# A change to a kernel

A Trainium2 kernel in raw Bass. Each change is traced through the code before it is run; then its result is given, and at the end why.

## The inputs

From the reference program:

~~~python
D_MODEL = 1024
BATCH = 1
SEQ = 256
DEPTH = 1
CHUNK = 64
ATT_HEADS = 8
HEAD_DIM = 64
ATT_WIDTH = ATT_HEADS * HEAD_DIM
LRU_WIDTH = D_MODEL - ATT_WIDTH
LRU_BLOCKS = 8
LRU_BLOCK_DIM = LRU_WIDTH // LRU_BLOCKS
CONV_WIDTH = 4
LRU_C = 8.0
Q_BLOCK = 128
N_GROUPS = 4
EXPERTS_PER_GROUP = 8
TOP_K_INNER = 2
D_EXPERT = 256
RMS_EPS = 1e-6
IN_SIZES = (ATT_WIDTH, ATT_WIDTH, ATT_WIDTH, ATT_HEADS, LRU_WIDTH, LRU_WIDTH)
IN_COLS = sum(IN_SIZES)
DEPTH_2 = 4
N_MIXERS = 3
D_FF = 2816
NORM_EPS = 1e-6
HALF_STEP = 0.5
ML_HEADS = 4
ML_DQK = D_MODEL // 8
ML_DV = D_MODEL // 4
ML_CHUNK = 64
ML_CONV = 4
ML_GATE_CAP = 15.0
ML_IN = 2 * ML_HEADS * ML_DQK + 2 * ML_HEADS * ML_DV + 2 * ML_HEADS
RW_HEAD = 64
RW_HEADS = D_MODEL // RW_HEAD
RW_LORA_W = 64
RW_LORA_A = 64
RW_LORA_G = 128
RW_LN_EPS = 64e-5
RT_HEADS = 4
RT_DK = D_MODEL // RT_HEADS
RT_DV = 2 * RT_DK
RT_CHUNK = 128
RT_ROPE_BASE = 10000.0
RT_IN = 2 * RT_HEADS * RT_DK + 2 * RT_HEADS * RT_DV
F32 = jnp.float32
def setup_inputs(seed=0):
    out = dict(first_inputs(seed))
    for name, value in second_inputs(seed + 1).items():
        if name != "x":
            out[name + "_2"] = value
    return out
def setup_inputs(seed=0):
    import zlib
    import numpy as np
    out = dict(_drawn_inputs(seed))
    spreads = {}
    factors = {'b_a': 8.0, 'b_x': 4.278, 'b_group': 2.821}
    for name, (base, spread) in spreads.items():
        noise = np.random.default_rng([zlib.crc32(name.encode()), seed]).standard_normal(out[name].shape)
        drawn = base * np.exp(spread * noise) if base else spread * noise
        out[name] = jnp.asarray(drawn.astype(out[name].dtype))
    for name, factor in factors.items():
        out[name] = (out[name] * factor).astype(out[name].dtype)
    return out
~~~

## The kernel

This version passes the check below. Parts that the changes do not touch are left out, as marked.

~~~python
from contextlib import ExitStack
import concourse.bass as bass
import numpy as np
from concourse import mybir
F32, F32R, I32 = mybir.dt.float32, mybir.dt.float32r, mybir.dt.int32
ACT, ALU = mybir.ActivationFunctionType, mybir.AluOpType
AX = mybir.AxisListType.X
P, T, D = 128, 256, 1024
KT, TT = D // P, T // P
RING, BANKS = 3, 4
PW = 256
EPS = 1e-6
# ... lines 13 to 22 left out
RW_HEADS, RW_N, RW_CHUNK = 16, 64, 64
# ... lines 24 to 55 left out
    for level in range(6):
# ... lines 57 to 91 left out
        self.end = "load"
# ... lines 93 to 99 left out
        if self.end in ("plain", "norm"):
# ... lines 101 to 106 left out
        self.end = "ready"
# ... lines 108 to 112 left out
        self.end, self.times, self.late, self.home = kind, times, [self.p - 2, self.p - 1], home
# ... lines 114 to 121 left out
def block_kernel(nc, d, out, consts, decays):
    ctx = ExitStack()
    with ctx:
        def sem(name):
            return ctx.enter_context(nc.semaphore(name))
# ... lines 127 to 133 left out
        X = sb("X", [P, TT, D])
# ... lines 135 to 139 left out
        raw = sb("raw", [P, RING, KT * PW])
        w_hi = sb("w_hi", [P, RING, KT * PW], F32R)
        w_lo = sb("w_lo", [P, RING, KT * PW], F32R)
# ... lines 143 to 165 left out
        def layout(prefix, *specs, at=None):
            a = work0 if at is None else at
            made = []
            for name, shape, *dt in specs:
                made.append(nc.alloc_sbuf_tensor_at(f"{prefix}_{name}", shape, dt[0] if dt else F32, offset=a))
                a += -(-int(np.prod(shape[1:])) * 4 // 32) * 32
            assert a <= nc.sbuf_usable_end, (prefix, a, nc.sbuf_usable_end)
            return made
        homes = {}
        def home_of(at):
            if at not in homes:
# ... lines 177 to 184 stand in the diff
        tensor_done = sem("tensor_done")
        evacuated = [sem(f"evacuated{i}") for i in range(BANKS)]
        acc_done = sem("acc_done")
        acc_scaled = sem("acc_scaled")
        acc_summed = sem("acc_summed")
        acc_rstd = sem("acc_rstd")
# ... lines 191 to 226 left out
        def C(name, rows=P):
            a, n = CON[name]
            return con[0:rows, a:a + n]
# ... lines 230 to 232 left out
        ident = C("ident")
        def sp_panel(sp, p, slot, views):
            if not isinstance(p, int) or p >= RING:
                sp.wait_ge(lo_made, p - (RING - 1))
# ... lines 237 to 240 left out
        def col_view(slot, cols=PW, rows=P):
            return raw[0:rows, slot, 0:KT * cols].rearrange("p (k c) -> p k c", c=cols)
        def row_view(slot, rows=P, tiles=2):
            return raw[0:rows, slot, 0:tiles * D].rearrange("p (k c) -> p k c", c=D)
        def act_split(act, slot, loads, used, size=KT * PW, rows=P):
# ... lines 246 to 248 left out
            act.activation(w_hi[0:rows, slot, 0:size], raw[0:rows, slot, 0:size], ACT.Copy).then_inc(hi_made, 1)
        def dve_split(dve, p, slot, size=KT * PW, rows=P):
            dve.wait_ge(hi_made, p + 1)
            dve.tensor_tensor(w_lo[0:rows, slot, 0:size], raw[0:rows, slot, 0:size],
                              w_hi[0:rows, slot, 0:size].bitcast(F32), ALU.subtract).then_inc(lo_made, 1)
# ... lines 254 to 267 left out
        def wait_evacuated(eng, n):
            eng.wait_ge(evacuated[n % BANKS], n // BANKS + 1)
# ... lines 270 to 293 left out
        def pe_columns_tok(pe, b, slot, hi=act_hi, lo=act_lo):
            for t in range(TT):
                for k in range(KT):
                    w, tok = slice(k * PW, k * PW + PW), slice(t * P, t * P + P)
# ... lines 298 to 300 left out
        def pe_narrow(pe, n, a, cols, tok, wait=None):
# ... lines 302 to 312 left out
        def pe_rows(pe, slot, k0, start, hi=mix_hi, lo=mix_lo):
            for k in range(2):
                for t in range(TT):
                    for half in range(2):
                        w, tok = slice(k * D + half * 512, k * D + half * 512 + 512), slice(t * P, t * P + P)
# ... lines 318 to 320 left out
        def pe_last_rows(pe, panels, ready, between=None):
            for t in range(TT):
                tok = slice(t * P, t * P + P)
# ... lines 324 to 344 left out
        def pe_project(pe, c, panels, columns, first=0, **more):
            for j in range(first, panels):
                p, n = c.p + j, c.n + j
                pe.wait_ge(lo_made, p + 1)
# ... lines 349 to 354 left out
        def act_high(act, c, t, scale, dst=act_hi):
# ... lines 356 to 365 left out
        def act_cross(act, c, g=None, dst=act_hi, low=True, late=True, home=None, deferred=False):
# ... lines 367 to 381 left out
            def spread(t):
                act.wait_ge(x_rstd, 2 * c.x_stats + t + 1)
                act.activation(diag[:, t, :], ident, ACT.Copy, scale=rstd[:, 2 + t:3 + t]).then_inc(diag_ready, 1)
# ... lines 385 to 393 left out
            if home is not None:
                q = c.late[0] + RING
                act.wait_ge(raw_loaded[q % RING], 16 * loads(q))
                act.activation(home_of(home)[0][:, :], raw[:, q % RING, :], ACT.Copy).then_inc(hi_made, 1)
# ... lines 398 to 433 left out
        def act_load(act, c, g):
            def spread(t):
                act.wait_ge(x_rstd, t + 1)
                act.activation(diag[:, t, :], ident, ACT.Copy, scale=rstd[:, 2 + t:3 + t]).then_inc(diag_ready, 1)
# ... lines 438 to 461 left out
        def dve_lower(dve, c, t, scale):
            for j in range(KT // 2):
                dve.wait_ge(norm_hi, 8 * c.norms + 4 * t + j + 1)
                for m in range(2):
                    k, tok = 2 * j + m, slice(t * P, t * P + P)
# ... lines 467 to 469 left out
        def dve_cross(dve, c, g=None, low=True, late=True, home=None, deferred=False):
# ... lines 471 to 498 left out
            def home_low():
                q = c.late[0] + RING
                dve.wait_ge(hi_made, q + 1)
                dve.tensor_tensor(home_of(home)[1][:, :], raw[:, q % RING, :], home_of(home)[0][:, :].bitcast(F32),
                                  ALU.subtract).then_inc(lo_made, 1)
# ... lines 504 to 551 left out
        def dve_load(dve, c, g):
            def lower(t):
                for j in range(KT // 2):
                    dve.wait_ge(norm_hi, 4 * t + max(j + 1, 4 * t * (j // 2)))
                    for k in (2 * j, 2 * j + 1):
                        tok = slice(t * P, t * P + P)
# ... lines 558 to 613 left out
        def pe_turn(pe, c, t, low=True, quarter=None, n=None):
# ... lines 615 to 617 left out
            for k in range(KT):
                if quarter is not None and k in (0, 2):
                    pe.wait_ge(x_quarter, quarter + 2 * t + k // 2 + 1)
                if k in (4, 6):
                    if t == 0:
                        pe_result_free(pe, n + k // 2)
                    elif low:
                        pe.wait_ge(normed, 8 * (c.lows - (quarter is not None)) + k // 2 + 1)
# ... lines 626 to 644 left out
            def wait(k):
                if k % 2 == 0:
                    pe.wait_ge(normed, 8 * (c.lows - 1) + 4 * t + k // 2 + 1)
            return wait
        def pe_half(pe, b, weights, t, wait=None, between=None):
            for k in range(KT):
# ... lines 651 to 654 left out
                w, tok = slice(k * PW, k * PW + PW), slice(t * P, t * P + P)
# ... lines 656 to 658 left out
        def pe_half_part(pe, b, weights, t, low):
            for k in range(KT):
                dst, w, tok = bank[b][:, t * PW:t * PW + PW], slice(k * PW, k * PW + PW), slice(t * P, t * P + P)
# ... lines 662 to 670 left out
        def pe_cross_raw(pe, c, home):
# ... lines 672 to 676 left out
            pe.wait_ge(lo_made, p + 1)
            pe_half(pe, n % BANKS, first, 0, after_norm(pe, c, 0))
            pe_result_free(pe, n + 1)
            pe.wait_ge(lo_made, p + 2)
# ... lines 681 to 686 left out
        def pe_load(pe, c):
# ... lines 688 to 696 left out
            for k in range(KT):
                pe.wait_ge(hi_made, p + 1)
                pe.wait_ge(norm_hi, k // 2 + 1)
                pe.matmul(dst, act_hi[:, k, 0:P], first[0][:, k * PW:k * PW + PW], start=k == 0, stop=False)
            pe.wait_ge(lo_made, p + 1)
# ... lines 702 to 708 left out
            pe.wait_ge(lo_made, p + 2)
# ... lines 710 to 714 left out
        def pe_cross_halves(pe, c, home=None):
# ... lines 716 to 723 left out
            pe.wait_ge(lo_made, p + 1)
# ... lines 725 to 730 left out
            if home is None:
                pe.wait_ge(lo_made, p + 2)
                pe_half(pe, (n + 1) % BANKS, second, 0)
            else:
                pe.wait_ge(hi_made, p + 2)
# ... lines 736 to 739 left out
                pe.wait_ge(lo_made, p + 2)
# ... lines 741 to 752 left out
        def sp_units(sp, c, units, gate, up, down):
            p0 = c.p
# ... lines 755 to 769 left out
        def pe_units(pe, c, units, between=None):
            p0, r0 = c.p, c.n
            def pair(p, off, u0, i, between=None):
                for j in range(2):
                    pe.wait_ge(lo_made, p + (j + 1))
                    for m in range(2):
                        r = r0 + 2 + 4 * u0 + 2 * j + m
                        pe.wait_ge(evacuated[r % BANKS], 2 * i + r // BANKS)
                        pe_wide(pe, r % BANKS, (p0 + off + j) % RING, m).then_inc(tensor_done, 1)
# ... lines 779 to 791 left out
            def down(p, off, i2, u_mod, start):
                pe.wait_ge(lo_made, p + 1)
# ... lines 794 to 796 left out
                pe_rows(pe, (p0 + off) % RING, 2 * u_mod, start).then_inc(tensor_done, 1)
# ... lines 798 to 812 left out
            def ready(i):
                pe.wait_ge(lo_made, p0 + tail + i)
# ... lines 815 to 817 left out
        def act_units(act, c, units):
            p0, r0, e0 = c.p, c.n, c.e
# ... lines 820 to 868 left out
        def dve_units(dve, c, units):
            p0, r0, hi0, e0 = c.p, c.n, c.hi, c.e
# ... lines 871 to 891 left out
            def low(h, u):
                dve.wait_ge(hi_done, u + (hi0 + 1))
                dve.tensor_tensor(mix_lo[:, 2 * h:2 * h + 2, :].rearrange("p a b -> p (a b)"), gated[:, h, :],
                                  mix_hi[:, 2 * h:2 * h + 2, :].rearrange("p a b -> p (a b)").bitcast(F32),
                                  ALU.subtract).then_inc(hidden_ready, 1)
# ... lines 897 to 903 left out
            dve.tensor_tensor(mix_lo[:, 0:2, :].rearrange("p a b -> p (a b)"), acc[0][:, :],
                              mix_hi[:, 0:2, :].rearrange("p a b -> p (a b)").bitcast(F32),
                              ALU.subtract).then_inc(hidden_ready, 1)
# ... lines 907 to 940 left out
        for name, (first, rows) in VEC.items():
# ... lines 942 to 967 left out
        def act_setup(act):
            act.dma_start(con[:, 0:P], consts[:, 0:P]).then_inc(ident_loaded, 16)
            act.dma_start(*vec_loads[0]).then_inc(mix_loaded, 16)
            for t in range(TT):
                act.dma_start(X[:, t, :], d["x"][0, t * P:t * P + P, :]).then_inc(x_loaded[t], 16)
# ... lines 973 to 991 left out
        class Steps:
            def __init__(self, name, steps):
                self.sem, self.at, self.size, self.count = sem(name), {k: i for i, k in enumerate(steps)}, len(steps), 0
            def done(self, ins, key, rep=0):
                assert self.count == rep * self.size + self.at[key], (key, self.count)
                self.count += 1
                ins.then_inc(self.sem, 1)
            def wait(self, eng, key, rep=0):
                eng.wait_ge(self.sem, rep * self.size + self.at[key] + 1)
# ... lines 1001 to 1085 left out
        def pe_att(pe, c):
# ... lines 1087 to 1095 left out
            def done(last):
                last.then_inc(tensor_done, 1)
            def project(x, j):
                p = c.p + A_PAN[x, j]
                pe.wait_ge(lo_made, p + 1)
# ... lines 1101 to 1185 left out
            def got(*key):
                act.wait_ge(tensor_done, E[key])
                return bank[N[key] % BANKS]
            def read(last, *key):
                last.then_inc(evacuated[N[key] % BANKS], 1)
# ... lines 1191 to 1205 left out
            def ahead(x, j):
                q = c.p + A_PAN[x, j] + RING
                act_split(act, q % RING, loads(q), E[x, j])
# ... lines 1209 to 1298 left out
            def read(last, *key):
                last.then_inc(evacuated[N[key] % BANKS], 1)
            def ahead(x, j):
                q = c.p + A_PAN[x, j] + RING
                dve_split(dve, q, q % RING)
# ... lines 1304 to 1491 left out
        def pe_moe(pe, c):
# ... lines 1493 to 1540 left out
            for j in range(4):
                b = result("share", j)
                for h in range(2):
                    e = 2 * j + h
                    for t in range(TT):
                        last = pe.matmul(b[:, h * T + t * P:h * T + t * P + P], combine[:, t, e:e + 1].to_broadcast([P, P]),
                                         ident, start=True, stop=True)
# ... lines 1548 to 1636 left out
            def got(*key):
                act.wait_ge(tensor_done, E[key])
                return bank[N[key] % BANKS] if key in N else None
# ... lines 1640 to 1647 left out
            def ahead(kind, u):
                split(MOE_PAN[kind, u] + RING, E[kind, u])
# ... lines 1650 to 1715 left out
        def dve_moe(dve, c):
# ... lines 1717 to 1731 left out
            def got(*key):
                dve.wait_ge(tensor_done, E[key])
                return bank[N[key] % BANKS] if key in N else None
            def read(last, *key):
                last.then_inc(evacuated[N[key] % BANKS], 1)
            def split(p):
# ... lines 1738 to 1740 left out
                dve.wait_ge(hi_made, p + 1)
                dve.tensor_tensor(w_lo[:, p % RING, :], moe_slab(p), w_hi[:, p % RING, :].bitcast(F32),
                                  ALU.subtract).then_inc(lo_made, 1)
            def ahead(kind, u):
                split(MOE_PAN[kind, u] + RING)
# ... lines 1746 to 1772 left out
            dve.tensor_tensor(e_all[:, :, :], inner[:, :, :], over(small[:, 2, :], TT, 8),
                              ALU.subtract).then_inc(router, 1)
# ... lines 1775 to 1840 left out
                    read(dve.tensor_tensor(gated[:, h, :], silu_out[:, h, :], b[:, :], ALU.mult), "U", u)
# ... lines 1842 to 1846 left out
            def hidden_lo(u):
                h = u % 2
                dve.wait_ge(hi_done, hi0 + u + 1)
                if u < DENSE:
                    dve.tensor_tensor(mix_lo[:, 2 * h:2 * h + 2, :].rearrange("p a b -> p (a b)"), gated[:, h, :],
                                      mix_hi[:, 2 * h:2 * h + 2, :].rearrange("p a b -> p (a b)").bitcast(F32),
                                      ALU.subtract).then_inc(hidden_ready, 1)
                else:
                    dve.tensor_tensor(mix_lo[:, 2 * h:2 * h + 2, 0:P], part[h][:, 0:2 * P].rearrange("p (a b) -> p a b", a=2),
                                      mix_hi[:, 2 * h:2 * h + 2, 0:P].bitcast(F32), ALU.subtract).then_inc(hidden_ready, 1)
            def outputs(u):
                r = u // PER_GROUP - 1
                for half in range(2):
                    cols = slice(half * 512, half * 512 + 512)
                    dve.wait_ge(out_hi, 2 * r + half + 1)
                    dve.tensor_tensor(moe_xlo[:, r, cols], outs[half][:, :], moe_xhi[:, r, cols].bitcast(F32),
                                      ALU.subtract).then_inc(out_lo, 1)
# ... lines 1864 to 1900 left out
        def pe_final(pe, c):
# ... lines 1902 to 1908 left out
            pe.wait_ge(lo_made, p + 1)
# ... lines 1910 to 1913 left out
            pe.wait_ge(lo_made, p + 2)
# ... lines 1915 to 2022 left out
        def pe_out_panels(pe, c, panels, ready, src):
            for j in range(panels - 2):
                pe.wait_ge(lo_made, c.p + j + 1)
# ... lines 2026 to 2028 left out
            def last_ready(i):
                pe.wait_ge(lo_made, c.p + panels - 1 + i)
# ... lines 2031 to 2067 left out
        def pe_ml(pe, c, r):
# ... lines 2069 to 2073 left out
            def done(last):
                last.then_inc(tensor_done, 1)
            def project(x, j):
                p = c.p + ML_PAN[x, j]
                pe.wait_ge(lo_made, p + 1)
# ... lines 2079 to 2167 left out
            def got(*key):
                act.wait_ge(tensor_done, E[key])
                return bank[N[key] % BANKS] if key in N else acc[key[1]]
            def read(last, *key):
                last.then_inc(evacuated[N[key] % BANKS], 1)
            def ahead(x, j):
                q = c.p + ML_PAN[x, j] + RING
                act_split(act, q % RING, loads(q), E[x, j])
# ... lines 2176 to 2250 left out
        def dve_ml(dve, c, r):
# ... lines 2252 to 2256 left out
            def got(*key):
                dve.wait_ge(tensor_done, E[key])
                return bank[N[key] % BANKS] if key in N else acc[key[1]]
            def read(last, *key):
                last.then_inc(evacuated[N[key] % BANKS], 1)
            def ahead(x, j):
                q = c.p + ML_PAN[x, j] + RING
                dve_split(dve, q, q % RING)
# ... lines 2265 to 2320 left out
            dve.nop().then_inc(evacuated[N["den",] % BANKS], 1)
# ... lines 2322 to 2327 left out
            def out(j):
# ... lines 2329 to 2335 left out
                dve.nop().then_inc(evacuated[N["turn", j] % BANKS], 1)
# ... lines 2337 to 2407 left out
        def pe_rt(pe, c):
# ... lines 2409 to 2413 left out
            def done(last):
                last.then_inc(tensor_done, 1)
            def project(x, j):
                p = c.p + RT_PAN[x, j]
                pe.wait_ge(lo_made, p + 1)
# ... lines 2419 to 2429 left out
            def retained(h):
                v = slice(h * RT_DV, (h + 1) * RT_DV)
                if h < 2:
                    rt_dve.wait(pe, f"S{2 * h + 1}")
# ... lines 2434 to 2541 left out
        def dve_rt(dve, c):
# ... lines 2543 to 2545 left out
            def ahead(x, j):
                q = c.p + RT_PAN[x, j] + RING
                dve_split(dve, q, q % RING)
# ... lines 2549 to 2584 left out
            def decayed(h):
                dve.wait_ge(tensor_done, E["S", h])
# ... lines 2587 to 2659 left out
                own_pool(pool.tensor_scalar(rt_rs[:, two], rt_ss[:, two], 1.0 / RT_DV, EPS, ALU.mult, ALU.add))
                rt_pool.done(pool.tensor_tensor(rt_rs[:, two], rt_rs[:, two], exponent[:, 0:2], ALU.pow), f"rs{h}")
            rt_moved(c)
            c.p += 8; c.e += 8; c.hi += 8
            c.ends("norm")
        KAPPA = float(np.exp(-0.5))
# ... lines 2666 to 2677 stand in the diff
        (rw_S,) = layout("rws", ("S", [P, 2, 512]), at=gain_at)
        chunked = lambda a: a[:, :, :].rearrange("p (c x) t -> p c (x t)", c=CHUNKS)
        rw_Z, rw_Y, rw_inv = chunked(rw_s0), chunked(rw_xx), chunked(rw_w)
        rw_rhs, rw_u = rw_tmp[:, 0, :], rw_tmp[:, 1, :]
        RW_MIXES = ["k", "w", "a", "g", "r", "v"]
        RW_MU = {"r": 0, "k": 1, "v": 2, "w": 3, "a": 4, "g": 5}
        RW_PANELS, RW_ODD, RW_HOME = 18, {}, 5 * 8192
        RW_PAN = {"k": 0, "l1": 4, "l2": 5, "r": 6, "v": 10, "out": 14}
        rw_extra, rw_extra2 = sem("rw_extra_loaded"), sem("rw_extra2_loaded")
        rw_mixed, rw_mhi, rw_mlow = sem("rw_mixed"), sem("rw_mixed_high"), sem("rw_mixed_low")
        rw_lora_high, rw_lora_low = sem("rw_lora_high"), sem("rw_lora_low")
        rw_cleared = sem("rw_cleared")
# ... lines 2690 to 2711 stand in the diff
            RW_DVE += [("out", 1), ("low", 1), ("scale", 2)] if ch == 3 else [("S", ch, 0), ("S", ch, 1)]
            RW_DVE += [("scale", ch - 1)] * (1 <= ch < 3) + [("out", 0)] * (ch == 2)
# ... lines 2714 to 2720 stand in the diff
        rw_act = Steps("rw_act", RW_ACT)
        rw_pool = Steps("rw_pool", ["ka", "norm", "bonus"] + [("rstd", *p) for ch in range(CHUNKS) for p in RW_PARTS[ch]])
        def rw_places(c):
            return {k: c.n + j for k, j in RW_RES.items()}, {k: c.e + j for k, j in RW_DONE.items()}
        def rw_moved(c):
            c.p += 14; c.n += len(RW_RES); c.e += len(RW_EV)
        def rw_set(x):
            return (mix_hi, mix_lo) if RW_MIXES.index(x) % 2 else (act_hi, act_lo)
        def rw_mix(x):
            return rw_a if x in "ka" else rw_s0
        def rw_cols(part):
            return (0, 8) if len(part) == 1 else (4 * part[1], 4 * part[1] + 4)
        def sp_rw(sp, c):
# ... lines 2734 to 2741 left out
            sp.wait_ge(lo_made, p - (RING - 1))
# ... lines 2743 to 2747 left out
            sp.wait_ge(lo_made, p - (RING - 1))
# ... lines 2749 to 2757 left out
        def pe_rw(pe, c):
            pe_cross(pe, c, low=False)
            N, E = rw_places(c)
            def B(*key):
                pe_result_free(pe, N[key])
                return bank[N[key] % BANKS]
            def done(last):
                last.then_inc(tensor_done, 1)
            def mix_ready(x):
                i = RW_MIXES.index(x)
                def wait(k):
                    if k % 2 == 0:
                        pe.wait_ge(rw_mlow, 4 * i + k // 2 + 1)
                return wait
            def project(x, panels=range(4)):
                hi, lo = rw_set(x)
                for j in panels:
                    p = c.p + RW_PAN[x] + j
                    pe.wait_ge(lo_made, p + 1)
# ... lines 2777 to 2780 left out
            pe.wait_ge(lo_made, p + 1)
# ... lines 2782 to 2800 left out
            pe.wait_ge(lo_made, p + 1)
# ... lines 2802 to 2824 left out
            rw_dve.wait(pe, "prod")
            for j in range(4):
                b = B("bonus", j)
                done(pe.matmul(b[:, :], C("head_ones"), rw_s0[:, 2 * j:2 * j + 2, :].rearrange("p a t -> p (a t)"),
                               start=True, stop=True))
            def each(k0=0, k1=8):
                for k in range(k0, k1):
                    for par in range(2):
                        yield k, slice(64 * par, 64 * par + 64)
# ... lines 2834 to 2867 stand in the diff
                    last = pe.matmul(b[rows, at], left(rows, k), right(rows, k), start=start and k == 4 * half,
                                     stop=stop and k == 4 * half + 3)
                return last
            def local(a, ch):
                return lambda rows, k: a[rows, ch, k * L:k * L + L]
            def chunk_of(a, ch):
                return lambda rows, k: a[rows, k, ch * L:ch * L + L]
            def small(a):
                return lambda rows, k: a[rows, k * L:k * L + L]
            def state(ch):
                return lambda rows, k: rw_S[rows, ch % 2, k * L:k * L + L]
            def turn(*part):
                b = B("turn", *part)
                rw_dve.wait(pe, ("scale", *part))
                k0, k1 = rw_cols(part)
                for k, rows in each(k0, k1):
                    last = pe.matmul(b[rows, k * L:k * L + L], rw_Y[rows, part[0], k * L:k * L + L], ident[rows, rows],
                                     start=True, stop=True)
                done(last)
# ... lines 2887 to 2893 stand in the diff
                        done(parts(half, acc[half], chunk_of(rw_h, ch), state(ch), False, True))
                if ch < 3:
                    for half in range(2):
# ... lines 2897 to 2902 stand in the diff
                                         rw_rhs[rows, k * L:k * L + L], start=True, stop=True)
                    done(last)
                if ch >= 2:
                    turn(ch - 2)
                y = [B("y", ch, half) for half in range(2)]
                for half in range(2):
                    parts(half, y[half], chunk_of(rw_rk, ch), chunk_of(rw_v, ch), True, False)
# ... lines 2910 to 2918 left out
                if ch < 3:
                    for half in range(2):
                        rw_act.wait(pe, ("rhs", ch, half))
                        parts(half, acc[half], local(rw_ak, ch + 1), chunk_of(rw_v, ch + 1), True, False)
            def out_rows(j, t, halves=(0, 1)):
                p, tok = c.p + RW_PAN["out"] + j, slice(t * P, t * P + P)
                pe.wait_ge(lo_made, p + 1)
                rw_dve.wait(pe, ("low", 3, j // 2) if t else ("low", 1))
# ... lines 2927 to 2935 left out
            rw_act.wait(pe, ("rhs", 3, 1))
# ... lines 2937 to 2952 left out
        def act_rw(act, c):
            late, p0 = c.late, c.p
# ... lines 2955 to 2957 left out
            def got(*key):
                act.wait_ge(tensor_done, E[key])
                return bank[N[key] % BANKS]
            def read(last, *key):
                last.then_inc(evacuated[N[key] % BANKS], 1)
# ... lines 2963 to 2970 left out
            def ahead(p, used):
                if p == RW_PAN["l1"]:
                    act.wait_ge(rw_extra, 32)
                elif p == RW_PAN["l2"]:
                    act.wait_ge(rw_extra2, 32)
                q = p0 + p
                act_split(act, q % RING, loads(q), used)
# ... lines 2978 to 2998 left out
            def blend(j):
                if j >= 2:
                    rw_dve.wait(act, ("kprime", j - 2))
# ... lines 3002 to 3048 left out
            rw_dve.wait(act, "xx")
# ... lines 3050 to 3052 left out
            rw_act.done(act.activation(rw_end[:, :, :], rw_w[:, :, L - 1::L], ACT.Exp, scale=-KAPPA), "end")
            rw_act.wait(act, "end")
            rw_act.done(act.activation(rw_w[:, :, :], rw_w[:, :, :], ACT.Exp, scale=-KAPPA), "e-")
            r_copy(2)
            ahead(11, E["r", 2])
            r_copy(3)
            ahead(12, E["r", 3])
            rw_dve.wait(act, "kk")
            for j in range(4):
                b = got("v", j)
# ... lines 3063 to 3078 stand in the diff
                rw_dve.wait(act, ("centre", *part))
                rw_act.done(act.activation(rw_Z[:, part[0], cols], rw_Y[:, part[0], cols], ACT.Square), ("square", *part))
            def high_out(*part):
                k0, k1 = rw_cols(part)
                rw_dve.wait(act, ("out", *part))
                rw_act.done(act.activation(mix_hi[:, k0:k1, part[0] * L:part[0] * L + L],
                                           rw_Y[:, part[0], k0 * L:k1 * L].rearrange("p (k s) -> p k s", s=L), ACT.Copy),
                            ("high", *part))
            for ch in range(CHUNKS):
# ... lines 3088 to 3107 left out
            act.activation(home_of(RW_HOME)[0][:, :], raw[:, q % RING, :], ACT.Copy).then_inc(hi_made, 1)
# ... lines 3109 to 3115 left out
        def dve_rw(dve, c):
            own, p0 = own_dve, c.p
            dve_cross(dve, c, norm_col(1, 2), low=False, late=False)
            N, E = rw_places(c)
            def got(*key):
                dve.wait_ge(tensor_done, E[key])
                return bank[N[key] % BANKS]
            def read(last, *key):
                last.then_inc(evacuated[N[key] % BANKS], 1)
# ... lines 3125 to 3135 left out
            def low(x, quarters=range(4)):
                hi, lo = rw_set(x)
                for q in quarters:
                    two = slice(2 * q, 2 * q + 2)
                    dve.wait_ge(rw_mhi, 4 * RW_MIXES.index(x) + q + 1)
                    dve.tensor_tensor(lo[:, two, :], rw_mix(x)[:, two, :], hi[:, two, :].bitcast(F32),
                                      ALU.subtract).then_inc(rw_mlow, 1)
            def ahead(p):
                dve_split(dve, p0 + p, (p0 + p) % RING)
            def lora(i):
                dve.wait_ge(rw_lora_high, i + 1)
                dve.tensor_tensor(rw_lora_lo[:, i, :], rw_lora[:, i, :], rw_lora_hi[:, i, :].bitcast(F32),
                                  ALU.subtract).then_inc(rw_lora_low, 1)
# ... lines 3149 to 3189 left out
            for j in range(4):
                two = slice(2 * j, 2 * j + 2)
                rw_act.wait(dve, ("m", j))
# ... lines 3193 to 3203 left out
            rw_dve.done(dve.tensor_tensor(rw_a[:, :, :], rw_a[:, :, :], rw_h[:, :, :], ALU.mult), "kk")
            low("v")
            ahead(9)
            rw_act.wait(dve, "e+")
            rw_dve.wait(dve, "kk")
            rw_dve.done(dve.tensor_tensor(rw_a[:, :, :], rw_a[:, :, :], rw_xx[:, :, :], ALU.mult), "b+")
            ahead(10)
            rw_act.wait(dve, "e-")
            kk, e = (a[:, :, :].rearrange("p k (c s) -> p k c s", s=L) for a in (rw_h, rw_w))
# ... lines 3213 to 3227 left out
            rw_dve.wait(dve, "prod")
            dve.tensor_tensor(rw_k[:, :, :], rw_k[:, :, :], rw_xx[:, :, :], ALU.mult)
            rw_dve.done(dve.tensor_tensor(rw_r[:, :, :], rw_r[:, :, :], rw_w[:, :, :], ALU.mult), "tilde")
            ahead(14)
            ahead(15)
            for j in range(4):
# ... lines 3234 to 3236 left out
                if j == 3:
                    wait_evacuated(dve, N["bonus", 2])
                last = dve.tensor_tensor(rw_bonus[:, two, :], b[:, :].rearrange("p (m t) -> p m t", m=2), rw_v[:, two, :],
                                         ALU.mult)
                read(last, "bonus", j)
            wait_evacuated(dve, N["bonus", 3])
            rw_dve.done(dve.nop(), "bonus")
            rw_dve.wait(dve, "tilde")
            def mask(name):
# ... lines 3246 to 3284 stand in the diff
                k0, k1 = rw_cols(part)
                ch = part[0]
                y = eight(rw_Y[:, ch, k0 * L:k1 * L])
                for half in range(2):
                    if len(part) == 1 or half == part[1]:
                        wait_evacuated(dve, N["y", ch, half])
                mean = rw_mean[:, ch, k0:k1]
                own(dve.tensor_reduce(mean, y, AX, ALU.add))
                rw_dve.done(dve.scalar_tensor_tensor(y, spread(mean, k1 - k0), -1.0 / RW_N, y, ALU.mult, ALU.add),
                            ("centre", *part))
            def var(*part):
                k0, k1 = rw_cols(part)
                rw_act.wait(dve, ("square", *part))
# ... lines 3298 to 3304 left out
            def out(*part):
                k0, k1 = rw_cols(part)
                ch = part[0]
                tok = slice(ch * L, ch * L + L)
                y = eight(rw_Y[:, ch, k0 * L:k1 * L])
                b = got("turn", *part)
                rw_pool.wait(dve, "bonus")
# ... lines 3312 to 3314 left out
            def low_out(*part):
                k0, k1 = rw_cols(part)
                rw_act.wait(dve, ("high", *part))
                rw_dve.done(dve.tensor_tensor(mix_lo[:, k0:k1, part[0] * L:part[0] * L + L], eight(rw_Y[:, part[0], k0 * L:k1 * L]),
                                              mix_hi[:, k0:k1, part[0] * L:part[0] * L + L].bitcast(F32), ALU.subtract), ("low", *part))
            def state(ch, half):
                cols = slice(256 * half, 256 * half + 256)
                new, old = rw_S[:, (ch + 1) % 2, cols], rw_S[:, ch % 2, cols]
                end = rw_end[:, 4 * half:4 * half + 4, ch:ch + 1].to_broadcast([P, 4, RW_N])
                dve.wait_ge(tensor_done, E["S", ch, half])
# ... lines 3325 to 3358 left out
            dve.wait_ge(hi_made, q + 1)
            dve.tensor_tensor(home_of(RW_HOME)[1][:, :], raw[:, q % RING, :], home_of(RW_HOME)[0][:, :].bitcast(F32),
                              ALU.subtract).then_inc(lo_made, 1)
# ... lines 3362 to 3365 left out
        def pool_rw(pool, c):
# ... lines 3367 to 3375 left out
            rw_dve.wait(pool, "bonus")
# ... lines 3377 to 3386 left out
            for ch in range(CHUNKS):
                for part in RW_PARTS[ch]:
                    k0, k1 = rw_cols(part)
                    v = rw_var[:, ch, k0:k1]
                    rw_dve.wait(pool, ("var", *part))
# ... lines 3392 to 3404 left out
        at = 0
# ... lines 3406 to 3412 left out
        def _(sp):
# ... lines 3414 to 3419 left out
            for t in range(TT):
                sp.wait_ge(x_quarter, 4 * (LAST_X - 1) + 2 * t + 2)
                sp.dma_start(out[0, t * P:t * P + P, :], X[:, t, :]).then_inc(out_stored, 16)
# ... lines 3423 to 3486 left out
~~~

## The check

Each version is built for the chip and then run in the instruction-level simulator with its race detector on. The run must end, and the outputs must be finite and agree with the reference within bounds. A version can fail by a data race, a semaphore race, a deadlock, NaN or inf, wrong values, a read of memory that it has not written, or a refusal by the build. The simulator fills memory that was never written with NaN and refuses most reads of bytes that still belong to an earlier tile. The race detector takes semaphore waits and drains, with what follows from them, as order. Queue order serves between TensorE's matmuls and transposes, except in the row-tile case below; on another engine it does not order a compute instruction's write after an earlier compute instruction's read, whatever the distance. It also counts as data races, when nothing orders them, two engines on one PSUM bank and 32-partition quadrant, reads included; two matmuls from different row tiles of one tiling mode into one bank and quadrant; and two Pool instructions in which different Q7 cores both read or both write the same 16 partitions, the cores being counted from each operand's start partition. A wait on an engine's compute instruction covers its earlier compute instructions. Most reads of SBUF or PSUM bytes last written under another tensor's name are refused, padding included.

## Change 1, to the kernel above

~~~diff
--- before.py
+++ after.py
@@ -177,8 +177,8 @@
                 homes[at] = [nc.alloc_sbuf_tensor_at(f"home_{part}{at}", [P, KT * PW], F32R, offset=work0 + at + j * KT * PW * 4)
                              for j, part in enumerate(("hi", "lo"))]
             return homes[at]
-        bank = [ctx.enter_context(nc.psum_tensor(f"bank{i}", [P, 512], F32)) for i in range(BANKS)]
-        acc = [ctx.enter_context(nc.psum_tensor(f"acc{i}", [P, 512], F32)) for i in range(BANKS)]
+        bank_all, acc_all = (ctx.enter_context(nc.psum_tensor(f"{x}_all", [P, BANKS * 512], F32)) for x in ("bank", "acc"))
+        bank, acc = ([x[:, i * 512:i * 512 + 512] for i in range(BANKS)] for x in (bank_all, acc_all))
         raw_loaded = [sem(f"raw_loaded{i}") for i in range(RING)]
         hi_made = sem("hi_made")
         lo_made = sem("lo_made")
@@ -2666,12 +2666,13 @@
         L, CHUNKS = RW_CHUNK, T // RW_CHUNK
         (rw_s0,) = layout("rw_low", ("s0", [P, 8, T]), at=scratch_at)
         (rw_g,) = layout("rw_gate", ("g", [P, 8, T]), at=scratch_at + 8192)
-        rw_h, rw_xx, rw_r, rw_k, rw_v, rw_a, rw_w, rw_tmp, rw_end, rw_norm, rw_mean, rw_var, rw_ka = layout(
-            "rw", ("h", [P, 8, T]), ("xx", [P, 8, T]), ("r", [P, 8, T]), ("k", [P, 8, T]), ("v", [P, 8, T]),
+        rw_hxr, rw_k, rw_v, rw_a, rw_w, rw_tmp, rw_end, rw_norm, rw_mean, rw_var, rw_ka = layout(
+            "rw", ("hxr", [P, 3, 8, T]), ("k", [P, 8, T]), ("v", [P, 8, T]),
             ("a", [P, 8, T]), ("w", [P, 8, T]), ("tmp", [P, 2, 512]), ("end", [P, 8, CHUNKS]), ("norm", [P, TT, 16]),
             ("mean", [P, CHUNKS, 8]), ("var", [P, CHUNKS, 8]), ("ka", [P, 8]))
         rw_lora_hi = nc.alloc_sbuf_tensor_at("rw_lora_hi", [P, 3, T], F32R, offset=work0 + 7 * 8192)
         rw_lora_lo = nc.alloc_sbuf_tensor_at("rw_lora_lo", [P, 3, T], F32R, offset=gain_at)
+        rw_h, rw_xx, rw_r = (rw_hxr[:, j, :, :] for j in range(3))
         rw_lora = rw_w[:, 0:3, :]
         rw_bonus, rw_ak, rw_rb, rw_rk = layout("rwm", ("bonus", [P, 8, T]), ("ak", [P, CHUNKS, 512]),
                                                ("rb", [P, 8, T]), ("rk", [P, 8, T]), at=act_at)
@@ -2690,22 +2691,24 @@
         RW_EV = [("k", j) for j in range(4)] + [("l1", x) for x in "wag"] + [("sum",)]
         RW_EV += [("l2", x, j) for x in "wag" for j in range(4)] + [("r", 0)] + [("norm", j) for j in range(4)]
         RW_EV += [("r", j) for j in range(1, 4)] + [("v", j) for j in range(4)] + [("bonus", j) for j in range(4)]
-        RW_EV += [(x, c) for c in range(CHUNKS) for x in ("T", "BT", "ak", "rb", "rk", "V2", "K2", "B2")]
+        RW_EV += [(x, ch) for ch in range(CHUNKS) for x in ("A", "V2", "K", "B2", "K2")]
         for l in range(1, 6):
-            RW_EV += [("Z", ch, l) for ch in range(CHUNKS)]
-            RW_EV += [(x, ch, l) for ch in range(CHUNKS) for x in "YX" if x == "Y" or l < 5]
+            RW_EV += [(x, ch, l) for x in "ZU" for ch in range(CHUNKS)]
         for ch in range(CHUNKS):
             RW_EV += [("rhs", ch, 0), ("rhs", ch, 1)]
             RW_EV += [("u", ch, 0), ("u", ch, 1)] + [("turn", ch - 2)] * (ch >= 2)
             RW_EV += [("S", ch, 0), ("S", ch, 1)] * (ch < 3) + [("y", ch, 0), ("y", ch, 1)]
         RW_EV += [("turn", 2), ("turn", 3, 0), ("turn", 3, 1)]
         RW_DONE = {k: j + 1 for j, k in enumerate(RW_EV)}
-        RW_RES = {k: j for j, k in enumerate(k for k in RW_EV if k[0] not in ("T", "rhs", "S"))}
+        RW_RES = {k: j for j, k in enumerate(k for k in RW_EV if k[0] not in ("A", "K", "rhs", "S", "Z"))}
+        rw_L = [rw_tmp[:, 0, :], rw_tmp[:, 1, :], rw_S[:, 0, :], rw_S[:, 1, :]]
+        RW_PAIR = {"A": slice(0, 2 * 512), "K": slice(2 * 512, 4 * 512)}
+        def rw_pair(x, i):
+            return acc_all[:, RW_PAIR[x]].rearrange("p (k i s) -> p k i s", i=2, s=RW_N)[:, :, i, :]
         RW_PARTS = {ch: [(ch,)] if ch < 3 else [(3, 0), (3, 1)] for ch in range(CHUNKS)}
-        RW_DVE = ["xx"] + [("kprime", j) for j in range(4)] + ["kk", "b+", "a-", "prod", "tilde", "bonus"] + [("link", ch, 1) for ch in range(CHUNKS)]
-        for l in range(2, 6):
-            RW_DVE += [("link", ch, l) for ch in range(CHUNKS)]
-        RW_DVE += [("inv", ch) for ch in range(CHUNKS)]
+        RW_DVE = ["xx"] + [("kprime", j) for j in range(4)] + ["kk", "b+", "a-", "prod", "tilde", "bonus"] + [(x, ch) for ch in range(CHUNKS) for x in ("A", "K", "Y0")]
+        for l in range(1, 5):
+            RW_DVE += [("Y", ch, l) for ch in range(CHUNKS)]
         for ch in range(CHUNKS):
             RW_DVE += [("low", ch - 3)] * (ch >= 3)
             RW_DVE += [("centre", ch - 1), ("var", ch - 1)] * (ch >= 1)
@@ -2714,7 +2717,7 @@
         RW_DVE += [("centre", 3, 0), ("centre", 3, 1), ("var", 3, 0), ("var", 3, 1), ("out", 2)]
         RW_DVE += [("scale", 3, 0), ("scale", 3, 1), ("low", 2), ("out", 3, 0), ("low", 3, 0), ("out", 3, 1), ("low", 3, 1)]
         rw_dve = Steps("rw_dve", RW_DVE)
-        RW_ACT = [("m", j) for j in range(4)] + ["e+", "end", "e-"]
+        RW_ACT = [("m", j) for j in range(4)] + ["e+", "end", "e-", "fill"] + [("Z", ch, l) for l in range(1, 6) for ch in range(CHUNKS)]
         for ch in range(CHUNKS):
             RW_ACT += [("rhs", ch, 0), ("rhs", ch, 1)] + [("square", ch - 1)] * (ch >= 1) + [("high", ch - 2)] * (ch >= 2)
         RW_ACT += [("square", 3, 0), ("square", 3, 1), ("high", 2), ("high", 3, 0), ("high", 3, 1)]
@@ -2834,34 +2837,33 @@
             rw_dve.wait(pe, "tilde")
             for ch in range(CHUNKS):
                 tok = slice(ch * L, ch * L + L)
-                for x, left, right in (("T", rw_a, rw_h), ("BT", rw_h, rw_a), ("ak", rw_k, rw_h), ("rb", rw_a, rw_r),
-                                       ("rk", rw_k, rw_r), ("V2", rw_v, None), ("K2", rw_k, None), ("B2", rw_a, None)):
-                    b = acc[ch] if x == "T" else B(x, ch)
-                    for k, rows in each():
-                        last = pe.matmul(b[rows, k * L:k * L + L], left[rows, k, tok],
-                                         right[rows, k, tok] if right is not None else ident[rows, rows],
-                                         start=True, stop=True)
+                for x, left in (("A", rw_a), ("V2", rw_v), ("K", rw_k), ("B2", rw_a), ("K2", rw_k)):
+                    if x in RW_PAIR:
+                        if ch:
+                            rw_dve.wait(pe, (x, ch - 1))
+                        for k, rows in each():
+                            out = acc_all[rows, RW_PAIR[x]].rearrange("p (k i s) -> p k i s", i=2, s=L)
+                            last = pe.matmul(out[:, k, :, :], left[rows, k, tok], rw_hxr[rows, 0:3:2, k, tok], start=True, stop=True)
+                    else:
+                        b = B(x, ch)
+                        for k, rows in each():
+                            last = pe.matmul(b[rows, k * L:k * L + L], left[rows, k, tok], ident[rows, rows], start=True, stop=True)
                     done(last)
             for l in range(1, 6):
                 for ch in range(CHUNKS):
-                    b = B("Z", ch, l)
-                    rw_dve.wait(pe, ("link", ch, l))
+                    tok = slice(ch * L, ch * L + L)
+                    rw_dve.wait(pe, ("Y", ch, l - 1) if l > 1 else ("Y0", ch))
+                    for k, rows in each():
+                        last = pe.matmul(acc[ch][rows, k * L:k * L + L], rw_L[ch][rows, k * L:k * L + L], rw_xx[rows, k, tok],
+                                         start=True, stop=True)
+                    done(last)
+                for ch in range(CHUNKS):
+                    b = B("U", ch, l)
+                    rw_act.wait(pe, ("Z", ch, l))
                     for k, rows in each():
                         at = (rows, ch, slice(k * L, k * L + L))
-                        last = pe.matmul(b[rows, k * L:k * L + L], rw_Z[at], rw_Y[at], start=True, stop=True)
+                        last = pe.matmul(b[rows, k * L:k * L + L], rw_Z[at], rw_inv[at], start=True, stop=True)
                     done(last)
-                for ch in range(CHUNKS):
-                    for x in "YX":
-                        if x == "X" and l == 5:
-                            continue
-                        b = B(x, ch, l)
-                        if x == "Y":
-                            wait_evacuated(pe, N["Z", ch, l])
-                        for k, rows in each():
-                            at = (rows, ch, slice(k * L, k * L + L))
-                            left, right = (rw_Z[at], rw_inv[at]) if x == "Y" else (rw_inv[at], rw_Z[at])
-                            last = pe.matmul(b[rows, k * L:k * L + L], left, right, start=True, stop=True)
-                        done(last)
             def parts(half, b, left, right, start, stop):
                 for k, rows in each(4 * half, 4 * half + 4):
                     at = slice(k % 4 * L, k % 4 * L + L)
@@ -2887,7 +2889,6 @@
             for ch in range(CHUNKS):
                 for half in range(2):
                     if ch == 0:
-                        rw_dve.wait(pe, ("inv", 3))
                         done(parts(half, acc[half], local(rw_ak, 0), chunk_of(rw_v, 0), True, True))
                     else:
                         rw_dve.wait(pe, ("S", ch - 1, half))
@@ -2897,6 +2898,7 @@
                         parts(half, acc[2 + half], chunk_of(rw_k, ch), chunk_of(rw_v, ch), True, False)
                 for half in range(2):
                     b = B("u", ch, half)
+                    wait_evacuated(pe, N["U", ch, 5])
                     rw_act.wait(pe, ("rhs", ch, half))
                     for k, rows in each(4 * half, 4 * half + 4):
                         last = pe.matmul(b[rows, k % 4 * L:k % 4 * L + L], rw_inv[rows, ch, k * L:k * L + L],
@@ -3063,16 +3065,19 @@
                 read(act.activation(rw_v[:, 2 * j:2 * j + 2, :], b[:, :].rearrange("p (m t) -> p m t", m=2), ACT.Copy),
                      "v", j)
                 ahead(13 + j, E["v", j])
+            rw_dve.wait(act, "tilde")
+            diagonal = C("ident2").unsqueeze(1).to_broadcast([P, 8 * CHUNKS, L])
+            rw_act.done(act.activation(rw_inv[:, :, :].rearrange("p c (k s) -> p (c k) s", s=L), diagonal, ACT.Copy), "fill")
             rw_dve.wait(act, "bonus")
             for ch in range(CHUNKS):
-                for x, dst in (("V2", rw_v), ("K2", rw_k), ("B2", rw_a)):
+                for x, dst in (("V2", rw_v), ("B2", rw_a), ("K2", rw_k)):
                     b = got(x, ch)
                     read(act.activation(dst[:, :, ch * L:ch * L + L], b[:, :].rearrange("p (k s) -> p k s", s=L), ACT.Copy),
                          x, ch)
             for l in range(1, 6):
                 for ch in range(CHUNKS):
-                    b = got("Z", ch, l)
-                    read(act.activation(rw_Z[:, ch, :], b[:, :], ACT.Copy), "Z", ch, l)
+                    act.wait_ge(tensor_done, E["Z", ch, l])
+                    rw_act.done(act.activation(rw_Z[:, ch, :], acc[ch][:, :], ACT.Copy), ("Z", ch, l))
             def square(*part):
                 k0, k1 = rw_cols(part)
                 cols = slice(k0 * L, k1 * L)
@@ -3246,39 +3251,36 @@
                 return C(name).unsqueeze(1).to_broadcast([P, 8, L])
             def eight(a):
                 return a.rearrange("p (k s) -> p k s", s=L)
+            def turned_inverse(ch):
+                return dve.transpose(rw_xx[:, :, ch * L:ch * L + L], eight(rw_inv[:, ch, :]))
+            def ahead_half(p, h):
+                q, cols = p0 + p, slice(h * 4 * PW, h * 4 * PW + 4 * PW)
+                dve.wait_ge(hi_made, q + 1)
+                last = dve.tensor_tensor(w_lo[:, q % RING, cols], raw[:, q % RING, cols], w_hi[:, q % RING, cols].bitcast(F32),
+                                         ALU.subtract)
+                if h:
+                    last.then_inc(lo_made, 1)
+            rw_act.wait(dve, "fill")
             for ch in range(CHUNKS):
-                inv, yt, z = eight(rw_inv[:, ch, :]), eight(rw_Y[:, ch, :]), eight(rw_Z[:, ch, :])
-                dve.wait_ge(tensor_done, E["T", ch])
-                own(dve.tensor_tensor(inv, eight(acc[ch][:, :]), mask("level0"), ALU.mult))
-                dve.tensor_tensor(inv, inv, mask("ident2"), ALU.add)
-                b = got("BT", ch)
-                read(dve.tensor_tensor(yt, eight(b[:, :]), mask("level0_ts"), ALU.mult), "BT", ch)
-                wait_evacuated(dve, N["BT", ch])
-                dve.tensor_tensor(yt, yt, mask("ident2"), ALU.add)
-                rw_dve.done(dve.tensor_tensor(z, eight(acc[ch][:, :]), mask("level1"), ALU.mult), ("link", ch, 1))
                 tok = slice(ch * L, ch * L + L)
-                for x, dst, m in (("ak", eight(rw_ak[:, ch, :]), "strict"), ("rb", rw_rb[:, :, tok], "incl"),
-                                  ("rk", rw_rk[:, :, tok], "incl")):
-                    b = got(x, ch)
-                    read(dve.tensor_tensor(dst, eight(b[:, :]), mask(m), ALU.mult), x, ch)
-                if ch == 0:
-                    ahead(16)
+                dve.wait_ge(tensor_done, E["A", ch])
+                dve.copy_predicated(eight(rw_inv[:, ch, :]), mask("level0").bitcast(I32), rw_pair("A", 0))
+                dve.tensor_tensor(eight(rw_L[ch]), rw_pair("A", 0), mask("strict"), ALU.mult)
+                rw_dve.done(dve.tensor_tensor(rw_rb[:, :, tok], rw_pair("A", 1), mask("incl"), ALU.mult), ("A", ch))
+                dve.wait_ge(tensor_done, E["K", ch])
+                dve.tensor_tensor(eight(rw_ak[:, ch, :]), rw_pair("K", 0), mask("strict"), ALU.mult)
+                rw_dve.done(dve.tensor_tensor(rw_rk[:, :, tok], rw_pair("K", 1), mask("incl"), ALU.mult), ("K", ch))
+                rw_dve.wait(dve, ("A", ch))
+                rw_dve.done(turned_inverse(ch), ("Y0", ch))
             for l in range(1, 6):
                 for ch in range(CHUNKS):
-                    inv, yt, z = rw_inv[:, ch, :], rw_Y[:, ch, :], rw_Z[:, ch, :]
-                    if l == 5:
-                        b = got("Y", ch, l)
-                        last = dve.tensor_tensor(inv, inv, b[:, :], ALU.add)
-                        read(last, "Y", ch, l)
-                        wait_evacuated(dve, N["Y", ch, l])
-                        rw_dve.done(dve.nop(), ("inv", ch))
-                        continue
-                    x = got("X", ch, l)
-                    b = got("Y", ch, l)
-                    read(dve.tensor_tensor(inv, inv, b[:, :], ALU.add), "Y", ch, l)
-                    read(dve.tensor_tensor(yt, yt, x[:, :], ALU.add), "X", ch, l)
-                    rw_dve.done(dve.tensor_tensor(eight(z), eight(acc[ch][:, :]), mask(f"level{l + 1}"), ALU.mult),
-                                ("link", ch, l + 1))
+                    b = got("U", ch, l)
+                    read(dve.copy_predicated(eight(rw_inv[:, ch, :]), mask(f"level{l}").bitcast(I32), eight(b[:, :])), "U", ch, l)
+                    if l < 5:
+                        wait_evacuated(dve, N["U", ch, l])
+                        rw_dve.done(turned_inverse(ch), ("Y", ch, l))
+                if l < 3:
+                    ahead_half(16, l - 1)
             def spread(a, n):
                 return a.unsqueeze(2).to_broadcast([P, n, RW_N])
             def centre(*part):
~~~

### Trace

1. Hunks in order.
 - (a) `bank`/`acc` become 512-column slices of `bank_all` and `acc_all`, [P, 2048] each.
 - (b) `rw_h`, `rw_xx`, `rw_r` become views of one tensor `rw_hxr`.
 - (c) The event tables change. `A` and `K` pairs live in `acc_all`, `Z` moves to `acc[ch]`, and `U` replaces `Y`/`X`. `rw_L` reuses `rw_tmp` and `rw_S`. RW_DVE gets `A, K, Y0` per chunk, then `Y`.
 - (d) RW_ACT gets `fill` and `Z`.
 - (e) PE: paired products, then Z and U loops.
 - (f) PE drops the wait on `inv 3`. It adds `wait_evacuated(pe, N["U", ch, 5])`.
 - (g) ACT fills `rw_inv` with the identity, then copies V2, B2, K2, and Z from `acc[ch]`.
 - (h) DVE: predicated copies, transposes, and two half splits of panel 16.

2. Hunk (a). Two tensors of 8 KiB per partition fill the 16 KiB of PSUM, as eight one-bank tensors did. Slice i starts at byte 2048·i, so every `bank[i]` and `acc[i]` is still exactly one bank. Other uses of these names in unprinted lines cannot be examined.

3. Hunk (b). h, xx and r were laid out at 0, 8192 and 16384, and `hxr` [P,3,8,256] covers the same 24576 bytes, so later offsets do not move. `rw_hxr[rows, 0:3:2, k, tok]` has shape [64, 2, 64] with a step of 4096 elements along the partition. That is a legal moving operand taking its partitions from dim 0. The output `out[:, k, :, :]` is 128 columns at k·128: k=0..3 stay in the first bank of the pair and k=4..7 in the second. No matmul crosses a bank.

4. Algebra. M = aᵀh is strict upper after masking. Z is Lᵀ·(inv)ᵀ = (inv·M)ᵀ, and U is Zᵀ·inv = inv·M·inv. The mask of level l then takes the block wanted. Does the DVE transpose, which the Trainium skill (VectorE: DVE Perf Modes) limits to 32×32 blocks, give invᵀ for 64×64? The transposes are made after levels 0 to 4, when `rw_inv` is block-diagonal with blocks of 2 up to 32. The off-diagonal 32-blocks are zero, so blockwise is enough. No transpose follows level 5 (`if l < 5`). The values are sound if the order is.

5. First reads. `rw_inv` is filled over all 32×64 columns by ACT after `tilde`, and DVE waits on `fill` before its first predicated copy. `rw_L[ch]` is written whole by DVE before PE reads it, under the names `rw_tmp` and `rw_S`. `rw_xx` is rewritten by the transpose after the DVE wait on `tilde`, which covers its last multiplication. In DVE, `rw_dve.wait(dve, ("A", ch))` covers the earlier predicated copy before the transpose reads `rw_inv`. In level l, `wait_evacuated(dve, N["U", ch, l])` does the same.

6. Paired banks during products. `A` uses acc[0], acc[1]; `K` uses acc[2], acc[3]; each is reused for every chunk. PE at ch=1 waits on `("A", 0)`, and at ch=3 on `("A", 2)`. It then overwrites acc[0..1] with A(3); likewise it waits on `("K", 2)` before K(3). Reuse inside this loop is guarded.

7. What guards the next reuse, from products to Z? Positions in this part of RW_DVE are A0,K0,Y0_0,A1,K1,Y0_1,A2,K2,Y0_2,A3,K3,Y0_3, i.e. base+1 to base+12. At l=1, ch=0, PE executes `rw_dve.wait(pe, ... ("Y0", ch))` with value base+3, then writes `acc[0][rows, ...]`. PE has already waited for `("K", 2)`, base+8, so this wait adds nothing. The DVE reads of A(3) from acc[0] and acc[1] end only with base+10: the predicated copy, the strict product and the incl product.

8. Can another wait carry that order? Between A(3) and Z(0,1), PE issues V2(3), K(3), B2(3), K2(3). `B("V2",3)`, `B("B2",3)` and `B("K2",3)` wait on `evacuated` of results four places earlier in RW_RES, which excludes A and K. Those are V2/B2/K2 results of chunks 1 and 2, released by ACT's `read(act.activation(...))`. ACT waits only on `tensor_done` for them; its last DVE waits are `tilde` and `bonus`. K(3) waits on base+8. None of these reaches base+10.

9. The next trips. Z(1,1) waits for base+6 and writes acc[1], which A(3) also occupies. Z(2,1) waits for base+9 and writes acc[2], which holds K(3) until DVE's base+11. Only Z(3,1), waiting base+12, is ordered with everything. So PE writes acc[0], acc[1] and acc[2] with no order against DVE's reads of chunk 3. It is also one bank and the same quadrants on two engines. The PSUM page of the Trainium skill calls this a collision that hardware does not arbitrate.

10. Reverse direction: could DVE be ahead anyway? No wait holds PE until DVE has read A(3). DVE's three reads for A(3) each cover 512 elements per partition from PSUM, and two more follow for K(3). Even if the timing happened to be favourable, the detector goes by waits and finds none. The overwrite could also corrupt `rw_inv`, `rw_L[3]` and `rw_rb` for chunk 3.

11. Remaining places.
 - ACT copies Z from `acc[ch]` after `tensor_done`. PE waits on `("Z", ch, l)` before U, so the next level's write to `acc[ch]` is ordered.
 - Dropping `inv 3` leaves the first rhs write on acc[0..1] covered by the Z waits at l=5, and `wait_evacuated(pe, N["U", ch, 5])` covers the read of `rw_inv`.
 - `rw_S[:, 1]` is overwritten by `state(0)` only after E["S", 0], later than PE's last read of `rw_L[3]`.
 - `ahead_half(16, ...)` runs at l=1 and l=2 with one increment of `lo_made`, as the single call had. Its `hi_made` comes from ACT's earlier `ahead(13 + j)`.
 - No cyclic wait shows: Y0 and Z advance in matching order.

12. Weighing. Layout, algebra and the other hazards hold. The fault met first is the write of Z(0,1) into acc[0], unordered with DVE's reads of A(3); Z(1,1) and Z(2,1) repeat it. The product and Z loops are printed whole. The forecast is a data race on PSUM. A build refusal of the predicated copy or of the multi-bank tensors is less likely.

Verdict before the run: it fails with a data race (chance of passing: 5 in 100).

### Result

The version failed with a data race.

~~~text
PsumBankConflict: PSUM bank conflict (core 0): PE WRITE(acc_all) and the earlier DVE READ(acc_all) both use PSUM bank 4, partitions 0-31, and nothing orders them: the earlier instruction is DVE instruction #1114 and engine PE is only synchronized with DVE instructions through #1110.
Prior Instruction I-7016 : DVE TensorTensor out=[dt.float32@rwm_rb_170_set+192:[[2048, 128], [256, 8], [1, 64]]] in=[dt.float32@acc_all_set+64:[[2048, 128], [128, 8], [1, 64]], dt.float32@con_58_set+704:[[1808, 128], [0, 8], [1, 64]]] op=AluOpType.mult  update:S[rw_dve]++1
Current Instruction I-16830 :  PE Matmult wait:S[rw_dve]>=14 out=[dt.float32@acc_all_set:[[2048, 64], [1, 64]]] in=[dt.float32@rw_hxr_155_set+2048:[[6144, 64], [1, 64]], dt.float32@rw_tmp_160_set:[[1024, 64], [1, 64]]] start_tensor_calc=True stop_tensor_calc=True tile_size=(64, 64) tile_position=(0, 0) 
~~~

## Trying a fix

Steps 7 to 9 found this fault. The PE wait `rw_dve >= 14` is `("Y0", 0)`, while DVE #1114 is the `rw_rb` product of `("A", 3)`, increment 21. A repair must order all paired reads, through `("K", 3)` at 22, before the first `Z` write.

~~~diff
--- before.py
+++ after.py
@@ -2850,4 +2850,5 @@
                             last = pe.matmul(b[rows, k * L:k * L + L], left[rows, k, tok], ident[rows, rows], start=True, stop=True)
                     done(last)
+            rw_dve.wait(pe, ("K", CHUNKS - 1))
             for l in range(1, 6):
                 for ch in range(CHUNKS):
~~~

The wait for 22 covers DVE's last reads of both pairs, so the writes of Z(0,1), Z(1,1) and Z(2,1) are ordered. It cannot close a cycle: DVE reaches `("K", 3)` needing only products already issued and the ACT fill, and no semaphore count moves. Later levels wait on ACT's Z copies. The remaining risk is a second fault hidden behind the first, in the mask signs, the reuse of `rw_S` or left-out readers; that weighs less than the closed order. Chance of passing: 87 in 100.

The patched version passed the check.

The run confirms that the wait on `("K", 3)` orders PE behind DVE; the patched version was not run on a chip. It cures the fault with more order than needed. "all paired reads ... before the first `Z` write" asks too much: `("A", 3)` suffices for `acc[0]` and `acc[1]`. Given up is the overlap of Z(0,1) and Z(1,1) with the two `K` products of chunk 3. The change stays whole; no other place needs mending.

## Why change 1 failed

The deciding rule comes from the check's text and the PSUM page of the Trainium skill: two engines on one bank and quadrant need an order. By that page a chip gives a collision error and mostly wrong reads; Z could also replace A before it is read. Before the change, T stayed in a separate `acc[ch]` through all levels, and Z went to rotating banks guarded by `B("Z", ch, l)`.

The trace in hindsight. The forecast was right, by the right cause. Steps 7 to 9 decided it, and their base positions agree with the message. Step 8's recount also holds: four places before V2(3), B2(3) and K2(3) stand K2(1), V2(2) and B2(2). The run names only Z of chunk 0 against the last read of A(3); the Z(1,1) and Z(2,1) cases of step 9 are likely and were not run separately, and the repair covers them. The patched version settles, for the simulator's check, the doubts over the predicated copy, the multi-bank tensors and the 32×32 transpose. The mask contents of step 4 rest on left-out lines.

To carry over. When a PSUM region shared by all iterations is next reused per iteration by another loop, check that the waits which the new writer's engine has taken by then, with what follows from them, cover the last reader of the final iteration, and not only the step with the same index.
